# First token tile: building the seven Strassen-Winograd activation operands with accumulating DMAs and sign-flipped norms, with a re-timed schedule

A Trainium2 kernel in Tile, reviewed for correctness before it was run.

## The reference

~~~python
import jax, jax.numpy as jnp
from jax import lax
import numpy as np
D_MODEL = 1024
BATCH = 1
SEQ = 2048
DEPTH = 1
CONV_WIDTH = D_MODEL
CONV_K = 3
N_Q_HEADS = 16
N_KV_HEADS = 4
HEAD_DIM = 64
ATTN_WIDTH = N_Q_HEADS * HEAD_DIM
KV_WIDTH = N_KV_HEADS * HEAD_DIM
WINDOW = 128
BLOCK = 128
N_BRANCHES = 2
EPS = 1e-6
NEG_INF = -1e30
IN_SIZES = (CONV_WIDTH, CONV_WIDTH, CONV_WIDTH, CONV_WIDTH,
            ATTN_WIDTH, KV_WIDTH, KV_WIDTH, ATTN_WIDTH,
            N_BRANCHES * D_MODEL)
IN_COLS = sum(IN_SIZES)
SPLIT_POINTS = tuple(int(c) for c in np.cumsum(IN_SIZES)[:-1])
kernel_name = "hybrid_shortconv_swa_sink_gated_block"
def rms_norm(x, g):
    xf = x.astype(jnp.float32)
    y = xf * lax.rsqrt(jnp.mean(xf * xf, axis=-1, keepdims=True) + EPS)
    return (y * g.astype(jnp.float32)).astype(x.dtype)
def causal_depthwise_conv(u, w):
    s = u.shape[1]
    up = jnp.pad(u, ((0, 0), (CONV_K - 1, 0), (0, 0)))
    y = up[:, 0:s] * w[0]
    for k in range(1, CONV_K):
        y = y + up[:, k:k + s] * w[k]
    return y
def sliding_window_attention(q, k, v, sinks):
    b, s = q.shape[0], q.shape[1]
    nb = s // BLOCK
    g = N_Q_HEADS // N_KV_HEADS
    qb = q.reshape(b, nb, BLOCK, N_KV_HEADS, g, HEAD_DIM)
    def band(t):
        tb = t.reshape(b, nb, BLOCK, N_KV_HEADS, HEAD_DIM)
        prev = jnp.pad(tb[:, :-1], ((0, 0), (1, 0), (0, 0), (0, 0), (0, 0)))
        return jnp.concatenate([prev, tb], axis=2)
    kb, vb = band(k), band(v)
    scale = HEAD_DIM ** -0.5
    scores = jnp.einsum('bnqhgd,bnkhd->bnhgqk', qb.astype(jnp.float32),
                        kb.astype(jnp.float32)) * scale
    blk = jnp.arange(nb)[:, None, None]
    q_pos = blk * BLOCK + jnp.arange(BLOCK)[None, :, None]
    k_pos = (blk - 1) * BLOCK + jnp.arange(2 * BLOCK)[None, None, :]
    diff = q_pos - k_pos
    valid = (diff >= 0) & (diff < WINDOW) & (k_pos >= 0)
    scores = jnp.where(valid[None, :, None, None], scores, NEG_INF)
    sink = sinks.astype(jnp.float32).reshape(N_KV_HEADS, g)[None, None, :, :, None, None]
    m = jnp.maximum(jnp.max(scores, axis=-1, keepdims=True), sink)
    p = jnp.exp(scores - m)
    p = p / (jnp.sum(p, axis=-1, keepdims=True) + jnp.exp(sink - m))
    out = jnp.einsum('bnhgqk,bnkhd->bnqhgd', p.astype(v.dtype), vb)
    return out.reshape(b, s, ATTN_WIDTH)
def hybrid_layer(x, norm_g, w_in, conv_w, q_norm_g, k_norm_g, sinks,
                 w_conv_out, w_attn_out, gate_b, w_out):
    b, s, _ = x.shape
    h = rms_norm(x, norm_g)
    u = jnp.einsum('bsd,dc->bsc', h, w_in)
    v_c, b_c, c_c, z_c, q, k, v, z_a, gate_logits = jnp.split(u, SPLIT_POINTS, axis=-1)
    y_c = b_c * causal_depthwise_conv(c_c * v_c, conv_w)
    y_c = y_c * jax.nn.silu(z_c)
    y_a = jnp.einsum('bsc,cd->bsd', y_c, w_conv_out)
    q = rms_norm(q.reshape(b, s, N_Q_HEADS, HEAD_DIM), q_norm_g)
    k = rms_norm(k.reshape(b, s, N_KV_HEADS, HEAD_DIM), k_norm_g)
    v = v.reshape(b, s, N_KV_HEADS, HEAD_DIM)
    o = sliding_window_attention(q, k, v, sinks) * jax.nn.silu(z_a)
    y_b = jnp.einsum('bsc,cd->bsd', o, w_attn_out)
    gates = jax.nn.sigmoid(gate_logits + gate_b)
    g_a, g_b = jnp.split(gates, N_BRANCHES, axis=-1)
    merged = g_a * y_a + g_b * y_b
    return x + jnp.einsum('bsd,de->bse', merged, w_out)
def setup_inputs(seed: int = 0) -> dict:
    key = jax.random.key(seed)
    ks = jax.random.split(key, 12)
    f32 = jnp.float32
    x = jax.random.normal(ks[0], (BATCH, SEQ, D_MODEL), f32)
    norm_g = 1.0 + 0.05 * jax.random.normal(ks[1], (DEPTH, D_MODEL), f32)
    w_in = jax.random.normal(ks[2], (DEPTH, D_MODEL, IN_COLS), f32) * D_MODEL ** -0.5
    conv_w = jax.random.normal(ks[3], (DEPTH, CONV_K, CONV_WIDTH), f32) * CONV_K ** -0.5
    q_norm_g = 1.0 + 0.05 * jax.random.normal(ks[4], (DEPTH, HEAD_DIM), f32)
    k_norm_g = 1.0 + 0.05 * jax.random.normal(ks[5], (DEPTH, HEAD_DIM), f32)
    sinks = 0.5 * jax.random.normal(ks[6], (DEPTH, N_Q_HEADS), f32)
    w_conv_out = jax.random.normal(ks[7], (DEPTH, CONV_WIDTH, D_MODEL), f32) * CONV_WIDTH ** -0.5
    w_attn_out = jax.random.normal(ks[8], (DEPTH, ATTN_WIDTH, D_MODEL), f32) * ATTN_WIDTH ** -0.5
    gate_b = 0.02 * jax.random.normal(ks[9], (DEPTH, N_BRANCHES * D_MODEL), f32)
    w_out = jax.random.normal(ks[10], (DEPTH, D_MODEL, D_MODEL), f32) * D_MODEL ** -0.5
    return {"x": x, "norm_g": norm_g, "w_in": w_in, "conv_w": conv_w,
            "q_norm_g": q_norm_g, "k_norm_g": k_norm_g, "sinks": sinks,
            "w_conv_out": w_conv_out, "w_attn_out": w_attn_out,
            "gate_b": gate_b, "w_out": w_out}
def reference(x, norm_g, w_in, conv_w, q_norm_g, k_norm_g, sinks,
              w_conv_out, w_attn_out, gate_b, w_out):
    for l in range(DEPTH):
        x = hybrid_layer(x, norm_g[l], w_in[l], conv_w[l], q_norm_g[l], k_norm_g[l],
                         sinks[l], w_conv_out[l], w_attn_out[l], gate_b[l], w_out[l])
    return x
_drawn_inputs = setup_inputs
def setup_inputs(seed=0):
    import zlib
    import numpy as np
    out = dict(_drawn_inputs(seed))
    spreads = {}
    factors = {'q_norm_g': 8.0, 'k_norm_g': 8.0, 'sinks': 200.0, 'gate_b': 8.0}
    for name, (base, spread) in spreads.items():
        noise = np.random.default_rng([zlib.crc32(name.encode()), seed]).standard_normal(out[name].shape)
        drawn = base * np.exp(spread * noise) if base else spread * noise
        out[name] = __import__('jax').numpy.asarray(drawn.astype(out[name].dtype))
    for name, factor in factors.items():
        out[name] = (out[name] * factor).astype(out[name].dtype)
    return out
~~~

## The kernel before

This version passed the check below.

Parts that the change does not touch are left out, as marked.

~~~python
from contextlib import ExitStack
import concourse.bass as bass
import concourse.tile as tile
from concourse import mybir
from concourse.masks import make_identity
from concourse._compat import with_exitstack
F32 = mybir.dt.float32
F32R = mybir.dt.float32r
I32 = mybir.dt.int32
AF = mybir.ActivationFunctionType
ALU = mybir.AluOpType
AX = mybir.AxisListType
P = 128
D = 1024
KC = D // P
T = 1024
H = 512
HB = H // P
NB = T // P
NH = 16
NKV = 4
G = NH // NKV
HD = 64
UC = 256
KP = KC // 2
EPS = 1e-6
NEG = -1e30
RSQRT_MAGIC = 0x5F3759DF
WARM = 10
Q_TWO = 0
WOVEN = 4
KV_BIG, W_FROM = 2, 8
W_LOADS = 0
KV_ORDER = 0
N_TAP, N_B = 3 * KC, 2 * KC
C_B, C_Q, C_K = N_TAP, N_TAP + N_B, N_TAP + N_B + 1
C_G = C_K + 1
C_S = C_G + KC
NC = C_S + NKV * 4
NC_WIDE = 96
COL_V, COL_B, COL_C, COL_Z = 0, 1024, 2048, 3072
COL_Q, COL_K, COL_VV, COL_ZA = 4096, 5120, 5376, 5632
COL_GA, COL_GB = 6656, 7680
COLS = {"q": COL_Q, "k": COL_K, "v": COL_VV, "b": COL_B, "ga": COL_GA, "gb": COL_GB, "z": COL_Z, "za": COL_ZA}
LH, UH = slice(0, HD), slice(HD, P)
QUADS = [slice(32 * k, 32 * k + 32) for k in range(4)]
TURN_WAIT = 3
V_, F_, B_, X_, L_, O_, S_ = 4, 2, 4, 9, 10, 13, 15
HALVES = (LH, UH)
FORMS = (1, 8, 5, 6, 2, 7, 3, 4)
Q_PARTS = [1, 4, 4, 0]
Q_SUMS = [8, 7, 6, 3]
ROOT = (1, 1, 1, 0)
BY_PE = [1, 0, 0, 0]
OP_X = [1, 1, 1, 7, 7, 7, 8, 11]
OP_P = [3, 2, 3, 4, 4, 4, 5, 6]
OP_L = [7, 8, 7, 7, 8, 7, 9, 7]
OP_R = [11, 13, 13, 14, 12, 14, 11, 14]
OP_F = [
    10, 15, 8, 12, 12, 18, 17, 19, 16, 16, 21, 22, 24, 22, 24, 24, 11, 15, 8, 11, 25, 23, 23, 25, 14,
    15, 19, 17, 29, 29, 29, 29]
OP_S = [15, 16, 16, 19, 21, 17, 23, 23, 20, 19, 22, 22, 27, 21, 23, 28]
OP_K = [11, 12, 18, 22, 8, 13, 20, 32, 15, 31, 26, 28, 39, 36]
SEQ0 = (
    "q0 q1 q2 q3 cv0 cv1 cv2 cv3 b0 cv4 cv5 b1 b2 cv6 cv7 b3 ga0 gb2 gb1 ga2 gb0 ga1 gb3 ga3 z0 "
    "z1 z2 z3 za0 za1 za2+za3 ya0+ya1 ya2+ya3 yb0+yb1 yb2+yb3")
SEQ1 = (
    "ga0+ga1 k q0 v q1 q2 cv0 q3 cv1 cv2 b0 cv3 ga3 b1 cv4 cv5 cv6 b2 cv7 gb1 b3 gb3 ga2 gb0 "
    "gb2 z0 z1 z2 z3 za0 za1 za2+za3 ya0+ya1 ya2+ya3 yb0+yb1 yb2+yb3")
STATS_AT = 115
ORDER = (1, 5, 6, 2, 7, 3, 4)
PAIR_PIECES = ((0, 0), (0, 1), (1, 0), (1, 1), (0, 2), (1, 2), (0, 3), (1, 3))
SUM_AT = {5: 0, 6: 1, 7: 2, 4: 3}
RAW_AT = {1: (0, 0), 2: (1, 0), 3: (1, 1)}
SET_AHEAD = 3
Z_AHEAD = 2
Y_AHEAD = 4
SET_STEP = 3
H_AT = (3, 15, 28, 80)
W_AT = [18, 30, 67, 84]
ADD_WAIT = 2
K_LOAD = 4
K_WAIT = 10
H_UP = 3
SUM_WAIT = 6
# ... lines 86 to 91 left out
EVAC = {(0, 0): 3, (1, 1): 4, (0, 1): 5, (1, 0): 6}
# ... lines 93 to 105 left out
):
    nc = tc.nc
    S = x.shape[1]
    NT = S // T
    x2, out2, xt2, w_in2 = x[0], out[0], xt, w_in
    w_co, w_ao, w_o = w_conv_out, w_attn_out, w_out[0]
    consts = ctx.enter_context(tc.tile_pool(name="consts", bufs=1))
    oppool = ctx.enter_context(tc.tile_pool(name="oppool", bufs=28))
    wpool = ctx.enter_context(tc.tile_pool(name="wpool", bufs=8))
    rawpool = ctx.enter_context(tc.tile_pool(name="rawpool", bufs=4))
    big = ctx.enter_context(tc.tile_pool(name="big", bufs=19))
    upool = ctx.enter_context(tc.tile_pool(name="upool", bufs=2))
    small = ctx.enter_context(tc.tile_pool(name="small", bufs=12))
    ps_x = ctx.enter_context(tc.tile_pool(name="ps_x", bufs=2, space=bass.MemoryType.PSUM))
    ps_y = ctx.enter_context(tc.tile_pool(name="ps_y", bufs=1, space=bass.MemoryType.PSUM))
    ps_s = ctx.enter_context(tc.tile_pool(name="ps_s", bufs=1, space=bass.MemoryType.PSUM))
    ps_m = ctx.enter_context(tc.tile_pool(name="ps_m", bufs=3, space=bass.MemoryType.PSUM))
    dram = ctx.enter_context(tc.tile_pool(name="dram", bufs=1, space=bass.MemoryType.DRAM))
    def slot(shape, dt, name):
        return big.tile(shape, dt, tag="big", name=name)
    def optile(name, shape=(P, 2, H), dt=F32R):
        return oppool.tile(list(shape), dt, tag="op", name=name)
    def x_bank(name):
        return ps_x.tile([P, H], F32, tag="x", name=name)
    def mbank(name):
        return ps_m.tile([P, HB, P], F32, tag="m", name=name)
    ET = mybir.EngineType
    ctx.enter_context(tc.manual_schedule(
        engines={ET.PE, ET.Activation, ET.DVE, ET.Pool, ET.SP}))
    q2d = [[dram.tile([P, 2 * NB, 2, 2, HD], F32, name=f"q2d{t}_{j}") for j in range(NKV)]
           for t in range(NT)]
    kd = [dram.tile([NKV, P, 2, T], F32, name=f"kd{t}") for t in range(NT)]
    vd = dram.tile([NKV, HD, S // HD + 2, P], F32, name="vd")
    rkd = [None] + [dram.tile([NKV, 2 * NB, HD], F32, name=f"rkd{t}") for t in range(1, NT)]
    od = [dram.tile([KC, P, T], F32, name=f"od{t}") for t in range(NT)]
    ocd = [dram.tile([KC, P, T], F32, name=f"ocd{t}") for t in range(NT)]
    ycd = [dram.tile([KC, P, T], F32, name=f"ycd{t}") for t in range(NT)]
    hd = [None] + [dram.tile([KC, P, T], F32, name=f"hd{t}") for t in range(1, NT)]
    sd = {}
    for key in [(k, t) for t in range(NT) for k in "hca"][1:] + [("w", 0)]:
        sd[key] = dram.tile([4, KP, P, H], F32, name="sd" + "_".join(str(i) for i in key))
    yd = [dram.tile([KC, P, T], F32, name=f"yd{t}") for t in range(NT)]
    md = [dram.tile([KC, P, T], F32, name=f"md{t}") for t in range(NT)]
    gd = [[dram.tile([KC, P, T], F32, name=f"gd{t}_{i}") for i in range(2)] for t in range(NT)]
    def hs(q):
        return slice(q * H, (q + 1) * H)
    cols = consts.tile([P, NC_WIDE], F32, name="cols")[:, 0:NC]
    nc.scalar.dma_start(cols, consts_in)
    zero = slot([P, H], F32R, "zero")
    zf = zero.bitcast(F32)
    nc.vector.memset(zf, 0.0)
    seen = small.tile([P, 1], F32, tag="sx", bufs=3, name="seen")
    nc.scalar.activation(out=seen, in_=zf[:, 0:1], func=AF.Sqrt)
    ident = consts.tile([P, P], F32, name="ident")
    make_identity(nc, ident)
    ones = slot([P, P], F32, "ones")
    nc.gpsimd.memset(ones, 1.0)
    mask_f = slot([P, 2, HD], F32, "mask_f")
    for h in range(2):
        nc.gpsimd.affine_select(
            out=mask_f[:, h, :], in_=ones[:, 0:HD], pattern=[[1, HD]], compare_op=ALU.is_gt,
            fill=0.0, base=h * HD, channel_multiplier=-1)
    mask_i = consts.tile([P, HD], I32, name="mask_i")
    for h in range(2):
        nc.gpsimd.tensor_copy(mask_i[HALVES[h]], mask_f[HALVES[h], h, :])
    negc = consts.tile([P, HD], F32, name="negc")
    nc.gpsimd.memset(negc, NEG)
    sink_r = cols[:, C_S:NC].rearrange("p (j h c) -> p j h c", h=2, c=2)
    nsink_r = consts.tile([P, NKV, 2, 2], F32, name="nsink_r")
    gqk = consts.tile([P, 1], F32, name="gqk")
    hbias = consts.tile([P, 2 * KC], F32, name="hbias")
    def zero_prev():
        for j in range(NKV):
            nc.gpsimd.dma_start(vd[j, :, 0:2].rearrange("k n d -> k (n d)"), zf[LH, 0 : 2 * P])
    def prep_cols():
        nc.vector.tensor_scalar(
            out=gqk, in0=cols[:, C_Q : C_Q + 1], scalar1=cols[:, C_K : C_K + 1],
            scalar2=HD ** -0.5, op0=ALU.mult, op1=ALU.mult)
        nc.vector.tensor_scalar(
            out=hbias, in0=cols[:, C_B:C_Q], scalar1=0.5, scalar2=None, op0=ALU.mult)
        nc.vector.tensor_scalar(
            out=nsink_r, in0=sink_r, scalar1=-1.0, scalar2=None, op0=ALU.mult)
    def tap(i, c):
        return cols[:, i * KC + c : i * KC + c + 1]
    halo = consts.tile([P, KC, 2], F32, name="halo")
    class Woven:
        def __init__(self):
            self.steps, self.inside = [], False
        def one(self):
            if self.steps and not self.inside:
                self.inside = True
                self.steps.pop(0)()
                self.inside = False
        def chain(self, *steps):
            left = list(steps)
# ... lines 201 to 210 left out
        def __getattr__(self, name):
            f = getattr(nc.vector, name)
            def g(*args, **kw):
                r = f(*args, **kw)
# ... lines 215 to 218 left out
    def rsqrt(a, n, name, src, scale, then, root=False):
        r = small.tile([P, n], F32, tag="sm", name=f"{name}_r")
        t = small.tile([P, n], F32, tag="sm", name=f"{name}_t")
        ts, stt = nc.vector.tensor_scalar, nc.vector.scalar_tensor_tensor
        first = lambda: ts(out=a, in0=src, scalar1=scale, scalar2=EPS, op0=ALU.mult, op1=ALU.add)
        if root:
            def rooted():
                first()
                nc.scalar.activation(out=t, in_=a, func=AF.Sqrt)
            steps = [rooted, lambda: nc.vector.reciprocal(out=r, in_=t)]
        else:
            steps = [
                first,
                lambda: ts(out=t.bitcast(I32), in0=a.bitcast(I32), scalar1=1, scalar2=None,
                           op0=ALU.logical_shift_right),
                lambda: ts(out=r.bitcast(I32), in0=t.bitcast(I32), scalar1=-1, scalar2=RSQRT_MAGIC,
                           op0=ALU.mult, op1=ALU.add)]
        for _ in range(1 if root else 3):
            steps += [
                lambda: nc.vector.tensor_tensor(out=t, in0=r, in1=r, op=ALU.mult),
                lambda: stt(out=t, in0=t, scalar=-0.5, in1=a, op0=ALU.mult, op1=ALU.mult),
                lambda: stt(out=r, in0=t, scalar=1.5, in1=r, op0=ALU.add, op1=ALU.mult)]
        return vec.chain(*steps, lambda: then(r))
    def split(hi, lo, src):
        nc.scalar.copy(hi, src)
        return vec.tensor_tensor(out=lo, in0=src, in1=hi.bitcast(F32), op=ALU.subtract)
    def add(o, a, b, eng=None):
        return (eng or vec).tensor_tensor(out=o, in0=a, in1=b, op=ALU.add)
    def sub(o, a, b, eng=None):
        return (eng or vec).tensor_tensor(out=o, in0=a, in1=b, op=ALU.subtract)
    def mul(o, a, b, eng=None):
        return (eng or vec).tensor_tensor(out=o, in0=a, in1=b, op=ALU.mult)
    plan, raws, ready, used, todo = [], {}, [], [0], []
    WRING, RAWS = 8, 4
    paired = set()
    live, rawlive = [0], [0]
    def load_half(i=None):
        if i is None:
            i = next(k for k in range(2 * len(plan)) if k not in raws)
        n, h = divmod(i, 2)
        kind, srcs, key = plan[n]
        name = "w" + "_".join(str(i) for i in key) + f"_raw{h}"
        if kind == "R":
            raw = rawpool.tile([P, 2, H], F32, tag="raw", name=name)
            for p in range(2):
                nc.sync.dma_start(raw[:, p], srcs[(2 * h + p) * P : (2 * h + p + 1) * P])
                for c in FIRST_X.get((i, p), ()):
                    xt_load(c, 0)
        else:
            raw = rawpool.tile([P, 2, KP, P], F32, tag="raw", name=name)
# ... lines 269 to 281 left out
    def wpair(name):
        return [wpool.tile([P, KP * UC], F32R, tag="w", name=f"{name}{i}") for i in "hl"]
    def pieces_of(n):
# ... lines 285 to 293 left out
        if kind:
# ... lines 295 to 301 left out
            def single():
                if n in paired:
                    hl = [slot([P, KP, P], F32R, f"{name}_d{i}") for i in "hl"]
                else:
                    d = wpool.tile([P, 2, KP, P], F32R, tag="w", name=f"{name}_d")
# ... lines 307 to 370 left out
    Y0 = ps_y.tile([P, H], F32, tag="y", name="Y")
    USES = (({1, 2}, 2), ({5, 6}, 2), ({7, 3}, 2), ({4}, 1))
    done = {}
    B_AT = {(0, 0): 1, (1, 0): 2, (0, 1): 8, (1, 1): 3}
    def product(ps, u, n, ops, start):
        force(u, n)
        hi, lo = ready[u][n]
# ... lines 378 to 387 left out
    def spare(name):
        return consts.tile([P, H], F32, tag="s5", bufs=2, name=name)
    def flat_bank(name):
        return mbank(name).rearrange("p b q -> p (b q)")
    def sunit(key, ops, fin, two=False, other=False):
# ... lines 393 to 397 left out
        Y = flat_bank(f"Y{nm}") if other else Y0
# ... lines 399 to 409 left out
        product(Y, u, 6, ops, False)
        add(vb, s5, Y)
        yield
        if not two:
            product(xb, u, 2, ops, False)
            fin(0, 0, xb)
            yield
        product(Y, u, 7, ops, False)
        fin(1, 1, (Y, s5))
        yield
        product(vb, u, 3, ops, False)
        fin(0, 1, vb)
        yield
        product(Y, u, 4, ops, False)
        fin(1, 0, Y)
        yield
    def qunit(key, ops, fin):
        u = unit(key)
        nm = "_".join(str(i) for i in key)
        for q in range(2):
            for i in range(2):
                ps = x_bank(f"Q{nm}_{i}_{q}")
                for p in range(2):
                    force(u, (i, p))
                    hi, lo = ready[u][i, p]
                    for j in range(KP):
                        b = ops[B_AT[p, q]][j]
                        for k, (w, m) in enumerate(((hi, 0), (hi, 1), (lo, 0))):
                            nc.tensor.matmul(
# ... lines 439 to 444 left out
    def kv_by_token(places, banks):
        for blocks, chunks, last in places:
            for c in chunks:
# ... lines 448 to 452 left out
                for b, k in pairs:
                    if b not in banks:
                        banks[b] = bank_of(b)
                    q, i = divmod(b, HB)
                    x = plain_ops[B_AT[c % 2, q]][c // 2]
                    m, w = terms[k]
                    nc.tensor.matmul(
                        banks[b], lhsT=x[:, m, i * P : (i + 1) * P], rhs=w[c % 2],
                        start=c == 0 and k == 0, stop=c == KC - 1 and k == 2)
                if last and c % 2 and c // 2 < KP - KV_BIG:
                    live[0] -= 2
            yield
    def into(dst, val, vector=False):
        if isinstance(val, tuple):
            add(dst, *val)
        elif vector:
            vec.tensor_copy(dst, val)
        else:
            nc.scalar.copy(dst, val)
    def plain(val, name):
        if isinstance(val, tuple):
            t = slot([P, H], F32, name)
            add(t, *val)
            return t
        return val
    def x_load(t, b, eng):
# ... lines 479 to 481 left out
        return xt
    def x_square(xt, ss, i, junk=None):
        nc.scalar.activation(out=xt if junk is None else junk, in_=xt, func=AF.Square, accum_out=ss[:, i : i + 1])
    def x_rsqrt(t, b0, n, ss, dst, root=False):
        ms = small.tile([P, n], F32, tag="sm", name=f"ms{t}_{b0}")
        return rsqrt(ms, n, f"hr{t}_{b0}", ss, 1.0 / D, lambda r: nc.vector.tensor_copy(dst, r), root)
    def x_roots(t, q, rs, pt=None):
        if pt is None:
            pt = mbank(f"ptr{t}_{q}")
        for b in range(HB):
            nc.tensor.transpose(pt[:, b, :], rs[:, b : b + 1].to_broadcast([P, P]), ident)
        rb = slot([P, H], F32, f"rb{t}_{q}")
        nc.scalar.copy(rb, pt.rearrange("p b q -> p (b q)"))
        return rb
    def gain(c):
        return cols[:, C_G + c : C_G + c + 1]
    def x_norm(h, c, rb):
        vec.scalar_tensor_tensor(
            out=h, in0=h, scalar=gain(c), in1=rb, op0=ALU.mult, op1=ALU.mult)
    def new_op(nm, m, j, ops):
        o = optile(f"op{nm}_{m}_{j}")
        ops.setdefault(m, {})[j] = o
        return o
    def op_split(t, m, j, src, ops):
        o = new_op(f"h{t}", m, j, ops)
        split(o[:, 0], o[:, 1], src)
    def raw_load(t, q, c, st):
        h = st["raw"][c, q] = slot([P, H], F32, f"h{t}_{q}_{c}")
        nc.gpsimd.dma_start(h, xt2[c * P : (c + 1) * P, t * T + q * H : t * T + (q + 1) * H])
    def norm_l(t, c, st):
        x_norm(st["raw"][c, 0], c, st["rb"][0])
    def third(c, st):
        raw = st["raw"]
        sub(raw[c - 1, 1], raw[c, 1], raw[c - 1, 1])
    def norm_r(t, c, st):
        x_norm(st["raw"][c, 1], c, st["rb"][1])
    def first_sum(j, st):
        raw = st["raw"]
        sub(raw[2 * j, 0], raw[2 * j, 1], raw[2 * j, 0], nc.gpsimd)
    def second_sum(j, st):
        raw = st["raw"]
        sub(raw[2 * j, 0], raw[2 * j + 1, 1], raw[2 * j, 0])
    def last_sum(j, st, to=None):
        raw = st["raw"]
        o = st.setdefault("t4", {})[j] = raw[2 * j, 0] if to is None else to
        sub(o, raw[2 * j + 1, 0], raw[2 * j, 0])
    def form(t, m, j, st):
        raw = st["raw"]
        src = {8: (0, 1), 1: (0, 0), 2: (1, 0), 3: (1, 1), 5: (0, 0), 6: (0, 0), 7: (0, 1)}.get(m)
        op_split(t, m, j, raw[2 * j + src[0], src[1]] if src else st["t4"][j], st["ops"])
    tick = [0]
    at = {}
    def put(n, f):
        at.setdefault(max(n, tick[0] + 1), []).append(f)
    def later(f):
        put(tick[0] + 1, f)
    def run(gen):
        while True:
            tick[0] += 1
            if next(gen, gen) is gen:
                tick[0] -= 1
                return
            hi, lo = (piece() if tick[0] >= W_FROM else None) or (None, None)
            if hi:
                hi()
# ... lines 547 to 560 left out
    rtok = consts.tile([P, NB], F32, name="rtok")
    class KV:
        def __init__(self):
            self.banks, self.ss, self.nats = {}, {}, {}
        def squares(self, n):
            q, i = divmod(n, 2)
            if i == 0:
                self.ss[q] = small.tile([P, 4 * HB], F32, tag="ss", bufs=3, name=f"kss0_{q}")
            sq = slot([P, H], F32, f"ksq0_{n}")
            nat = self.nats[n] = slot([P, 2, UC], F32, f"k0_{n}_n")
            for k in range(2):
                b = 2 * n + k
                rooted[q]()
                nc.scalar.activation(
                    out=nat[:, k], in_=self.banks[b][:, 0:UC], func=AF.Copy, scale=rtok[:, b : b + 1])
            nc.scalar.activation(out=sq, in_=nat.rearrange("p k c -> p (k c)"), func=AF.Square)
            put(tick[0] + 1, lambda: vec.tensor_reduce(
                out=self.ss[q][:, i * 8 : (i + 1) * 8], in_=sq.rearrange("p (h d) -> p h d", d=HD),
                axis=AX.X, op=ALU.add))
        def values(self, n):
            rooted[n // 2]()
            for b in (2 * n, 2 * n + 1):
                v = slot([P, NKV, 2, HD], F32R, f"v0_{b}")
                src = self.banks[b][:, UC:].rearrange("p (j d) -> p j d", d=HD)
                r = rtok[:, b : b + 1]
                nc.scalar.activation(out=v[:, :, 0], in_=src, func=AF.Copy, scale=r)
                vec.scalar_tensor_tensor(
                    out=v[:, :, 1], in0=src, scalar=r, in1=v[:, :, 0].bitcast(F32),
                    op0=ALU.mult, op1=ALU.subtract)
                for e, half in enumerate(HALVES):
                    nc.gpsimd.dma_start(
                        vd[:, :, 2 * (b + 1) + e].rearrange("j k d -> k j d"),
                        v[half].bitcast(F32).rearrange("p j l d -> p j (l d)"))
        def rms(self, q):
            ms = small.tile([P, 4 * HB], F32, tag="sm", name=f"k0_{q}_ms")
# ... lines 596 to 608 left out
    def k_out(t, i, q, src):
        nm = f"k{t}_{i}_{q}"
        hi, lo = slot([P, H], F32R, f"{nm}_h"), slot([P, H], F32R, f"{nm}_l")
        split(hi, lo, src)
        for e in range(2):
            for l, src in enumerate((hi, lo)):
                nc.gpsimd.dma_start(
                    kd[t][2 * i + e, :, l, hs(q)].rearrange("(o d) t -> d o t", d=HD),
                    src[HALVES[e]].bitcast(F32).unsqueeze(1).to_broadcast([HD, 2, H]))
    def head_square(pt, name):
        sq = pt.rearrange("p b q -> p (b q)")
        nc.scalar.activation(out=sq, in_=sq, func=AF.Square)
        return sq
    def head_reduce(sq, ss, n):
        vec.tensor_reduce(
            out=ss[:, n * 8 : (n + 1) * 8], in_=sq.rearrange("p (h d) -> p h d", d=HD), axis=AX.X, op=ALU.add)
    def head_rms(ss, name, then, root=False):
        ms = small.tile([P, 32], F32, tag="sm", name=f"{name}_ms")
        rsqrt(ms, 32, name, ss, 1.0 / HD, then, root)
    rqs = {}
    def squares_sum(a, name):
        got = small.tile([P, 32], F32, tag="sm", name=f"{name}_g")
        both = small.tile([P, 32], F32, tag="sm", name=f"{name}_b")
# ... lines 632 to 634 left out
        return both, [
            lambda k=k: nc.vector.tensor_tensor(
                out=both[QUADS[k]], in0=av[QUADS[k], k % 2], in1=got[QUADS[k]], op=ALU.add)
            for k in range(4)]
    def fin_q(t, j):
        by_pe = t == 0 and BY_PE[j]
        ss = small.tile([P, 32 if by_pe else 64], F32, tag="ss" if by_pe else "ss4", bufs=3 if by_pe else 2, name=f"qss{t}_{j}")
        left = [4]
        def fin(i, q, val):
# ... lines 644 to 659 left out
            def reduce(sq):
                if by_pe:
                    head_reduce(sq, ss, 2 * i + q)
                else:
                    n = 2 * i + q
                    vec.tensor_reduce(
                        out=ss[:, n * 16 : (n + 1) * 16], in_=sq.rearrange("p (h d) -> p h d", d=32),
                        axis=AX.X, op=ALU.add)
                left[0] -= 1
                if left[0] == 0:
                    put(tick[0] + 1, rms)
            put(tick[0] + 1 + (Q_SUMS[j] if t == 0 else TURN_WAIT), sums)
        def parts(i, q, qt):
            nm = f"q{t}_{j}_{i}_{q}"
            hi, lo = slot([P, H], F32R, f"{nm}_h"), slot([P, H], F32R, f"{nm}_l")
            nc.scalar.activation(out=hi, in_=qt, func=AF.Copy, scale=gqk)
            vec.scalar_tensor_tensor(
                out=lo, in0=qt, scalar=gqk, in1=hi.bitcast(F32), op0=ALU.mult, op1=ALU.subtract)
            for e in range(2):
                for half, src in ((LH, hi), (UH, lo)):
                    nc.gpsimd.dma_start(
                        q2d[t][j][half, q * 2 * HB : (q + 1) * 2 * HB, i, e, :],
                        src[HALVES[e]].bitcast(F32).rearrange("p (b x) -> p b x", x=HD))
        def rms():
            if by_pe:
                head_rms(ss, f"q{t}_{j}", by_query, t == 0 and ROOT[j])
            else:
                both, adds = squares_sum(ss, f"q{t}_{j}")
                vec.chain(*adds)
                head_rms(both, f"q{t}_{j}", by_query, t == 0 and ROOT[j])
        def by_query(r):
            rq = consts.tile([P, 2, HB, 2, 2], F32, tag="rq", bufs=4, name=f"rq{t}_{j}")
            if not by_pe:
                vec.tensor_copy(rq, r.rearrange("p (c q b h) -> p q b h c", c=2, q=2, h=2))
                rqs[t, j] = rq
# ... lines 695 to 701 left out
    def fin_k(t):
        ss = small.tile([P, 64], F32, tag="ss4", bufs=2, name=f"kss{t}")
        kts = {}
        def fin(i, q, val):
# ... lines 706 to 713 left out
            def reduce(sq):
                kts[i, q] = kt
                n = 2 * i + q
                vec.tensor_reduce(
                    out=ss[:, n * 16 : (n + 1) * 16], in_=sq.rearrange("p (h d) -> p h d", d=32),
                    axis=AX.X, op=ALU.add)
                if len(kts) == 4:
                    put(tick[0] + 1, rms)
# ... lines 722 to 726 left out
        def kept(r):
            rt = small.tile([P, 32], F32, tag="sm", name=f"k{t}_rt")
            vec.transpose(out=rt, in_=r)
            for a in range(4):
                e, s = divmod(a, 2)
                for i in range(2):
                    to = rkd[t][2 * i + e, :, s * 32 : (s + 1) * 32]
                    nc.gpsimd.dma_start(to, rt[32 * a + 16 * i : 32 * a + 16 * i + 16])
            for n, (i, q) in enumerate(kts):
                put(tick[0] + K_LOAD + n, lambda i=i, q=q: load(i, q))
                put(tick[0] + K_WAIT + 2 * n, lambda i=i, q=q: scaled(i, q))
        rows = {}
        def load(i, q):
            rb = rows[i, q] = slot([P, H], F32, f"k{t}_{i}_{q}_r")
            for e in range(2):
                src = rkd[t][2 * i + e, q * NB : (q + 1) * NB].rearrange("n x -> (n x)")
                nc.gpsimd.dma_start(rb[HALVES[e]], src.unsqueeze(0).to_broadcast([HD, H]))
        def scaled(i, q):
            kt = kts[i, q]
# ... lines 746 to 748 left out
    def fin_v(t):
        def fin(i, q, val):
# ... lines 751 to 753 left out
            def turn():
                pt = turn4(vt, f"pt{nm}")
                hb = (t * NB + q * HB + 1) * 2
                for e in range(2):
                    v = slot([P, HB, 2, HD], F32R, f"{nm}_{e}")
                    split(v[:, :, 0], v[:, :, 1], pt[:, :, HALVES[e]])
                    for n, half in enumerate(HALVES):
                        to = vd[2 * i + e, :, hb : hb + 2 * HB].rearrange(
                            "k (b n) d -> k b n d", n=2)[:, :, n]
                        nc.gpsimd.dma_start(
                            to, v[half].bitcast(F32).rearrange("p b l d -> p b (l d)"))
            put(tick[0] + 1, turn)
        return fin
    lows = [consts.tile([P, 2, 2 * P], F32R, name=f"lows{i}") for i in range(2)]
# ... lines 768 to 802 left out
    def att_scores(t, j, b, ld):
# ... lines 804 to 807 left out
        sp = ps_s.tile([P, 2, 2, 2 * P], F32, tag="s", name=f"s{nm}")
# ... lines 809 to 824 left out
        st = small.tile([P, 6, G], F32, tag="st", name=f"st{nm}")
# ... lines 826 to 847 left out
    def att_flip(t, j, b, p):
# ... lines 849 to 851 left out
        fd = dram.tile([P, G * P], F32, name=f"fd{nm}")
# ... lines 853 to 905 left out
    def fin_cv(t, k, ys):
        u = upool.tile([P, 2 * H + 2], F32, tag="u", name=f"u{t}_{k}")
# ... lines 908 to 946 left out
    def fin_g(t, w, j):
# ... lines 948 to 959 left out
        return fin
    def sums_of(key, j, r, eng, n0=None):
        def first():
            sub(r[0, 0], r[0, 1], r[0, 0])
# ... lines 964 to 980 left out
    def load_set(key, n0, ops):
        nm = "_".join(str(i) for i in key)
        raw = raw_of(key)
        for idx, m in enumerate(ORDER):
            for jj in range(2):
# ... lines 986 to 992 left out
                def ld(m=m, jj=jj, src=src, got=got):
                    if jj == 0:
                        pair = upool.tile([P, 2 * H + 2], F32, tag="u", name=f"in{nm}_{m}_{jj}")
# ... lines 996 to 1008 left out
                for i in range(2):
                    put(n, lambda i=i, f=put_in: f(i))
    def fin_z(t, j, src, nm, key, to, at_of, eng):
        got, left = {}, [4]
        second, first = sums_of(key, j, got, eng)
# ... lines 1014 to 1039 left out
    def fin_y(t, w, j, at_of):
        th = {}
        nm = "ya" if w == 0 else "yb"
        def get(i, q):
            k = 2 * j + i
            th[i, q] = slot([P, H], F32, f"th{nm}{t}_{k}_{q}")
# ... lines 1046 to 1059 left out
    def fin_o(n):
        xrs = {}
        def rows_of(i):
            return slice((2 * n + i) * P, (2 * n + i + 1) * P)
        def get(i, q):
            xr = xrs[i, q] = slot([P, H], F32, f"xr{n}_{i}_{q}")
            nc.sync.dma_start(xr, x2[rows_of(i), hs(q)])
# ... lines 1067 to 1084 left out
    def h_stats(t, n0):
        st = x_state(t)
        xs, rt, seen_ = st["x"], {}, {}
        def ld(b):
            xs[b] = upool.tile([P, 2 * H + 2], F32, tag="u", name=f"x{t}_{b}")[:, 0:D]
            r0 = t * T + b * P
            nc.gpsimd.dma_start(xs[b], x2[r0 : r0 + P, :])
        def square(b):
            if b % 2 == 0:
                st["ss"][b] = small.tile([P, 2], F32, tag="sx", bufs=3, name=f"ss{t}_{b}")
            x_square(xs[b], st["ss"][b - b % 2], b % 2)
        def norm(b0):
            q, i = divmod(b0, HB)
            if i == 0:
                rt[q] = small.tile([P, HB], F32, tag="sr", bufs=2, name=f"rt{t}_{q}")
# ... lines 1100 to 1107 left out
    def h_prep(t, n0):
        st = x_state(t)
        rb = {}
        def roots(q):
            if q == 0:
                rb["banks"] = ps_s.tile([P, 2, HB, P], F32, tag="s", name=f"ptr{t}")
# ... lines 1114 to 1116 left out
        for j in range(KP):
            r = {}
            def ld(q, j=j, r=r):
                if j < H_UP and q == 0:
                    for p in range(2):
                        two = upool.tile([P, 2 * H + 2], F32, tag="u", name=f"h{t}_{2 * j + p}")
# ... lines 1123 to 1145 left out
    NJ = KC // 2
    for t in range(NT):
# ... lines 1148 to 1154 left out
        for word in (SEQ0, SEQ1)[t].split():
            both_ = word.split("+")
            for name in both_:
# ... lines 1158 to 1163 left out
                elif key == "cv":
                    s((key, t, j), (w_in2, COL_C + j * P), (w_in2, COL_V + j * P))
                elif j is None:
                    at_((key, t), COLS[key])
                else:
# ... lines 1169 to 1171 left out
    for n in range(S // P // 2):
        t, c0 = divmod(2 * n * P, T)
        if n < 2:
            paired.add(len(plan))
        s(("o", n), (md[t], c0), (md[t], c0 + P))
    state = {}
    def x_state(t):
        return state.setdefault(t, {"raw": {}, "ops": {}, "x": {}, "ss": {}})
    st = x_state(0)
    raw, ops, xs = st["raw"], st["ops"], st["x"]
    xts, plain_ops = {}, {}
    FIRST_X = {(0, 0): (1,), (0, 1): (2, 3), (1, 0): (4,), (1, 1): (5,), (2, 0): (6,), (2, 1): (7,)}
    def xt_load(c, q):
        if c not in xts:
            xts[c] = optile(f"xt{c}", (P, T), F32)
        h = raw[c, q] = xts[c][:, hs(q)]
        nc.sync.dma_start(h, xt2[c * P : (c + 1) * P, hs(q)])
    xt_load(0, 0)
    for n in range(4):
# ... lines 1191 to 1193 left out
    def plain_op(c, q):
        o = new_op("p", B_AT[c % 2, q], c // 2, plain_ops)
        h = raw[c, q]
        nc.scalar.activation(out=o[:, 0], in_=h, func=AF.Copy, scale=gain(c))
        vec.scalar_tensor_tensor(
            out=o[:, 1], in0=h, scalar=gain(c), in1=o[:, 0].bitcast(F32),
            op0=ALU.mult, op1=ALU.subtract)
    for n in range(2):
        open_prep()
    for n in range(KC // 2):
        u, h = divmod(n, 2)
        if n < KP - KV_BIG:
# ... lines 1206 to 1211 left out
        for p in range(2):
            if n == p == 0:
                vec.tensor_copy(w[0][p], raws[n][:, p])
                plain_op(0, 0)
                sub(w[1][p], raws[n][:, p], w[0][p].bitcast(F32))
            else:
                plain_op(2 * n + p, 0)
                split(w[0][p], w[1][p], raws[n][:, p])
    used[0] = 2
    def first_w(n):
# ... lines 1222 to 1224 left out
    def rows(q):
        for b in range(q * HB, (q + 1) * HB):
            xs[b] = x_load(0, b, nc.sync)
    first_w(3)
    rows(0)
    first_w(2)
    for c in range(KC):
        xt_load(c, 1)
    first_w(1)
    rows(1)
    def stats(q, i0):
        if i0 == 0:
            st["ss"][q] = small.tile([P, HB], F32, tag="sx", bufs=3, name=f"ss0_{q}")
        for i in range(i0, i0 + 2):
            x_square(xs[q * HB + i], st["ss"][q], i)
    rooted = {}
    def roots(q):
        rooted[q] = x_rsqrt(0, q * HB, HB, st["ss"][q], rtok[:, q * HB : (q + 1) * HB], True)
    def turned(q):
        rooted[q]()
        if q == 0:
            rooted["banks"] = ps_s.tile([P, 2, HB, P], F32, tag="s", name="ptr0")
        st.setdefault("rb", {})[q] = x_roots(
            0, q, rtok[:, q * HB : (q + 1) * HB], rooted["banks"][:, q])
    def t4(j):
        last_sum(j, st, slot([P, H], F32, f"t4_{j}"))
    put(1, prep_cols)
    for n, f in zip(OP_X, (
            lambda: stats(0, 0), lambda: stats(0, 2), lambda: roots(0), lambda: turned(0),
            lambda: stats(1, 0), lambda: stats(1, 2), lambda: roots(1), lambda: turned(1))):
        put(n, f)
    for c in (0, 2, 4, 6, 1, 3, 5, 7):
        put(OP_P[c], lambda c=c: plain_op(c, 1))
    for c in (0, 2, 4, 6, 1, 3, 5, 7):
        put(OP_L[c], lambda c=c: norm_l(0, c, st))
    def forms(i):
        for j in range(KP):
            put(OP_F[KP * i + j], lambda j=j: form(0, FORMS[i], j, st))
    def each(i, f):
        for j in range(KP):
            put(OP_S[KP * i + j], lambda j=j: f(j))
    def rights(p):
        for j in range(KP):
            put(OP_R[2 * j + p], lambda c=2 * j + p: norm_r(0, c, st))
    forms(0)
    rights(0)
    forms(1)
    each(0, lambda j: first_sum(j, st))
    forms(2)
    rights(1)
    each(1, lambda j: second_sum(j, st))
    forms(3)
    forms(4)
    each(2, lambda j: third(2 * j + 1, st))
    forms(5)
    each(3, t4)
    forms(6)
    forms(7)
    KV_AT = {"p": OP_K[:4], "v": OP_K[4:8], "r": OP_K[8:10], "b": OP_K[10:]}
    kv = KV()
    for n in range(4):
        put(KV_AT["p"][n], lambda n=n: kv.squares(n))
        put(KV_AT["v"][n], lambda n=n: kv.values(n))
    for q in range(2):
        put(KV_AT["r"][q], lambda q=q: kv.rms(q))
    halves = {}
    def bank_of(b):
        if b == 0:
# ... lines 1293 to 1297 left out
        if b % 2 == 0:
            halves[b] = ps_s.tile([P, 2, H], F32, tag="s", name=f"kv{b}")
        return halves[b - b % 2][:, b % 2]
    first = [(range(HB), (c,), False) for c in range(KC)]
    run(kv_by_token(first, kv.banks))
    zero_prev()
# ... lines 1304 to 1331 left out
    for t in range(NT):
        ops = state[t]["ops"]
        ys, opa, opb = {}, {}, {}
        t0 = tick[0] + 1 if t else 1
        a0 = t0 + (14 if t else 0)
        attention(t, [a0 + n for n in (AT0, AT1)[t]])
        def unit_of(name, at_of):
            key, j = name.rstrip("0123456789"), int(name[-1]) if name[-1].isdigit() else None
            o = {"ya": opa, "yb": opb}.get(key, ops)
            if key == "k":
                return (key, t), o, fin_k(t)
# ... lines 1343 to 1352 left out
            elif key == "z":
                fin = fin_z(t, j, lambda k, q: yd[t][k, :, hs(q)], "z", ("c", t), ycd[t], at_of, nc.sync)
            elif key == "za":
                fin = fin_z(t, j, lambda k, q: od[t][k, :, hs(q)], "za", ("a", t), ocd[t], at_of, nc.gpsimd)
            else:
                fin = fin_y(t, int(key == "yb"), j, at_of)
            return (key, t, j), o, fin
        if t + 1 < NT:
            h_stats(t + 1, tick[0] + STATS_AT)
        for word in (SEQ0, SEQ1)[t].split():
            n = tick[0] + 1
            if word == "z0":
# ... lines 1365 to 1407 left out
def kernel(**inputs):
# ... lines 1409 to 1414 left out
    for name, a in _layout(_np, **{k: _np.asarray(v) for k, v in inputs.items()}).items():
        a = _np.ascontiguousarray(a)
        arrays[f"in_{name}"] = a
        args.append(nc.dram_tensor(f"in_{name}", a.shape, mybir.dt.from_np(a.dtype), kind="ExternalInput").ap())
    args.append(nc.dram_tensor("out_0", arrays["in_x"].shape, F32, kind="ExternalOutput").ap())
# ... lines 1420 to 1424 left out
~~~

## The change

The change takes the four families of block sums of the first token tile off VectorE and GpSimd and gives them to accumulating DMAs issued from the Pool queue. An accumulating DMA can only add, so half of the normalised blocks are stored negated through a negated gain column. The forms listed in `MINUS` get their sign back while they are split into high and low parts. The tick tables are re-tuned for the new latencies, q1 joins q0 on the PE path for its statistics, and the q0 stores move to the SP queue.

~~~diff
--- before.py
+++ after.py
@@ -50,17 +50,18 @@
 FORMS = (1, 8, 5, 6, 2, 7, 3, 4)
 Q_PARTS = [1, 4, 4, 0]
 Q_SUMS = [8, 7, 6, 3]
 ROOT = (1, 1, 1, 0)
-BY_PE = [1, 0, 0, 0]
+BY_PE = [1, 1, 0, 0]
 OP_X = [1, 1, 1, 7, 7, 7, 8, 11]
 OP_P = [3, 2, 3, 4, 4, 4, 5, 6]
 OP_L = [7, 8, 7, 7, 8, 7, 9, 7]
 OP_R = [11, 13, 13, 14, 12, 14, 11, 14]
 OP_F = [
-    10, 15, 8, 12, 12, 18, 17, 19, 16, 16, 21, 22, 24, 22, 24, 24, 11, 15, 8, 11, 25, 23, 23, 25, 14,
+    10, 13, 8, 12, 12, 18, 17, 19, 17, 18, 21, 22, 22, 23, 25, 26, 11, 15, 8, 11, 25, 23, 23, 25, 14,
     15, 19, 17, 29, 29, 29, 29]
-OP_S = [15, 16, 16, 19, 21, 17, 23, 23, 20, 19, 22, 22, 27, 21, 23, 28]
+OP_S = [13, 14, 14, 14, 18, 19, 22, 23, 14, 19, 18, 20, 21, 22, 25, 26]
+MINUS = (1, 3, 6, 7)
 OP_K = [11, 12, 18, 22, 8, 13, 20, 32, 15, 31, 26, 28, 39, 36]
 SEQ0 = (
     "q0 q1 q2 q3 cv0 cv1 cv2 cv3 b0 cv4 cv5 b1 b2 cv6 cv7 b3 ga0 gb2 gb1 ga2 gb0 ga1 gb3 ga3 z0 "
     "z1 z2 z3 za0 za1 za2+za3 ya0+ya1 ya2+ya3 yb0+yb1 yb2+yb3")
@@ -148,9 +149,10 @@
     md = [dram.tile([KC, P, T], F32, name=f"md{t}") for t in range(NT)]
     gd = [[dram.tile([KC, P, T], F32, name=f"gd{t}_{i}") for i in range(2)] for t in range(NT)]
     def hs(q):
         return slice(q * H, (q + 1) * H)
-    cols = consts.tile([P, NC_WIDE], F32, name="cols")[:, 0:NC]
+    wide = consts.tile([P, NC_WIDE], F32, name="cols")
+    cols, ngain = wide[:, 0:NC], wide[:, NC_WIDE - KC :]
     nc.scalar.dma_start(cols, consts_in)
     zero = slot([P, H], F32R, "zero")
     zf = zero.bitcast(F32)
     nc.vector.memset(zf, 0.0)
@@ -177,8 +179,10 @@
     def zero_prev():
         for j in range(NKV):
             nc.gpsimd.dma_start(vd[j, :, 0:2].rearrange("k n d -> k (n d)"), zf[LH, 0 : 2 * P])
     def prep_cols():
+        nc.vector.tensor_scalar(
+            out=ngain, in0=cols[:, C_G : C_G + KC], scalar1=-1.0, scalar2=None, op0=ALU.mult)
         nc.vector.tensor_scalar(
             out=gqk, in0=cols[:, C_Q : C_Q + 1], scalar1=cols[:, C_K : C_K + 1],
             scalar2=HD ** -0.5, op0=ALU.mult, op1=ALU.mult)
         nc.vector.tensor_scalar(
@@ -494,42 +498,50 @@
         nc.scalar.copy(rb, pt.rearrange("p b q -> p (b q)"))
         return rb
     def gain(c):
         return cols[:, C_G + c : C_G + c + 1]
-    def x_norm(h, c, rb):
+    def x_norm(h, c, rb, minus=False):
         vec.scalar_tensor_tensor(
-            out=h, in0=h, scalar=gain(c), in1=rb, op0=ALU.mult, op1=ALU.mult)
+            out=h, in0=h, scalar=ngain[:, c : c + 1] if minus else gain(c), in1=rb,
+            op0=ALU.mult, op1=ALU.mult)
     def new_op(nm, m, j, ops):
         o = optile(f"op{nm}_{m}_{j}")
         ops.setdefault(m, {})[j] = o
         return o
     def op_split(t, m, j, src, ops):
         o = new_op(f"h{t}", m, j, ops)
-        split(o[:, 0], o[:, 1], src)
+        if m not in MINUS:
+            split(o[:, 0], o[:, 1], src)
+            return
+        nc.scalar.activation(out=o[:, 0], in_=src, func=AF.Copy, scale=-1.0)
+        vec.scalar_tensor_tensor(
+            out=o[:, 1], in0=src, scalar=-1.0, in1=o[:, 0].bitcast(F32),
+            op0=ALU.mult, op1=ALU.subtract)
     def raw_load(t, q, c, st):
         h = st["raw"][c, q] = slot([P, H], F32, f"h{t}_{q}_{c}")
         nc.gpsimd.dma_start(h, xt2[c * P : (c + 1) * P, t * T + q * H : t * T + (q + 1) * H])
     def norm_l(t, c, st):
-        x_norm(st["raw"][c, 0], c, st["rb"][0])
-    def third(c, st):
-        raw = st["raw"]
-        sub(raw[c - 1, 1], raw[c, 1], raw[c - 1, 1])
+        x_norm(st["raw"][c, 0], c, st["rb"][0], c % 2 == 0)
     def norm_r(t, c, st):
-        x_norm(st["raw"][c, 1], c, st["rb"][1])
+        x_norm(st["raw"][c, 1], c, st["rb"][1], c % 2 == 1)
+    def gather(o, a):
+        nc.gpsimd.dma_start(o, a, accum_op=ALU.add)
     def first_sum(j, st):
         raw = st["raw"]
-        sub(raw[2 * j, 0], raw[2 * j, 1], raw[2 * j, 0], nc.gpsimd)
+        gather(raw[2 * j, 0], raw[2 * j, 1])
     def second_sum(j, st):
         raw = st["raw"]
-        sub(raw[2 * j, 0], raw[2 * j + 1, 1], raw[2 * j, 0])
-    def last_sum(j, st, to=None):
+        gather(raw[2 * j, 0], raw[2 * j + 1, 1])
+    def third(j, st):
         raw = st["raw"]
-        o = st.setdefault("t4", {})[j] = raw[2 * j, 0] if to is None else to
-        sub(o, raw[2 * j + 1, 0], raw[2 * j, 0])
+        gather(raw[2 * j, 1], raw[2 * j + 1, 1])
+    def last_sum(j, st):
+        raw = st["raw"]
+        gather(raw[2 * j + 1, 0], raw[2 * j, 0])
     def form(t, m, j, st):
         raw = st["raw"]
-        src = {8: (0, 1), 1: (0, 0), 2: (1, 0), 3: (1, 1), 5: (0, 0), 6: (0, 0), 7: (0, 1)}.get(m)
-        op_split(t, m, j, raw[2 * j + src[0], src[1]] if src else st["t4"][j], st["ops"])
+        p, q = {8: (0, 1), 1: (0, 0), 2: (1, 0), 3: (1, 1), 5: (0, 0), 6: (0, 0), 7: (0, 1), 4: (1, 0)}[m]
+        op_split(t, m, j, raw[2 * j + p, q], st["ops"])
     tick = [0]
     at = {}
     def put(n, f):
         at.setdefault(max(n, tick[0] + 1), []).append(f)
@@ -676,9 +688,9 @@
             vec.scalar_tensor_tensor(
                 out=lo, in0=qt, scalar=gqk, in1=hi.bitcast(F32), op0=ALU.mult, op1=ALU.subtract)
             for e in range(2):
                 for half, src in ((LH, hi), (UH, lo)):
-                    nc.gpsimd.dma_start(
+                    (nc.sync if t == j == 0 else nc.gpsimd).dma_start(
                         q2d[t][j][half, q * 2 * HB : (q + 1) * 2 * HB, i, e, :],
                         src[HALVES[e]].bitcast(F32).rearrange("p (b x) -> p b x", x=HD))
         def rms():
             if by_pe:
@@ -1245,10 +1257,8 @@
         if q == 0:
             rooted["banks"] = ps_s.tile([P, 2, HB, P], F32, tag="s", name="ptr0")
         st.setdefault("rb", {})[q] = x_roots(
             0, q, rtok[:, q * HB : (q + 1) * HB], rooted["banks"][:, q])
-    def t4(j):
-        last_sum(j, st, slot([P, H], F32, f"t4_{j}"))
     put(1, prep_cols)
     for n, f in zip(OP_X, (
             lambda: stats(0, 0), lambda: stats(0, 2), lambda: roots(0), lambda: turned(0),
             lambda: stats(1, 0), lambda: stats(1, 2), lambda: roots(1), lambda: turned(1))):
@@ -1274,11 +1284,11 @@
     rights(1)
     each(1, lambda j: second_sum(j, st))
     forms(3)
     forms(4)
-    each(2, lambda j: third(2 * j + 1, st))
+    each(2, lambda j: third(j, st))
     forms(5)
-    each(3, t4)
+    each(3, lambda j: last_sum(j, st))
     forms(6)
     forms(7)
     KV_AT = {"p": OP_K[:4], "v": OP_K[4:8], "r": OP_K[8:10], "b": OP_K[10:]}
     kv = KV()
~~~

## The check

The check is the build for the chip, then a run in the instruction-level simulator with its race detector on. The run must end, and the outputs must be finite and agree with the reference within bounds. The ways it can end:

A. it passes
B. a data race: two accesses to the same memory (SBUF, PSUM or DRAM) that nothing orders, a PSUM bank conflict among them
C. a semaphore race: a wait that different increments can meet, or an increment or clear that is not ordered with a wait and can change what the wait sees
D. deadlock or hang: instructions wait on each other for ever, whether the build finds the cycle, the simulator stops, or the run times out
E. NaN or inf turns up in an output or on the way
F. wrong values: finite, but they differ from the reference by more than the check allows
G. a read of memory that was never written or still holds another tile's data, or an access out of bounds
H. the build refuses the kernel: no space, an operand or instruction that the hardware rules do not allow, or a check of the builder such as low-precision accumulation
I. the chip stops the program with an error

## The review, before the run

**Signs.** After the norms, raw[2j,0] = -A00, raw[2j,1] = A01, raw[2j+1,0] = A10 and raw[2j+1,1] = -A11.
- `first_sum` gives A01-A00, the old form 5.
- `second_sum` gives A01-A00-A11, the negative of the old form 6.
- `third` gives A01-A11, the negative of the old form 7.
- `last_sum` gives A10+A01-A00-A11, the old form 4.
- Forms 1 and 3 read negated blocks, so `MINUS = (1, 3, 6, 7)` is right.
- The negated split computes hi from -src and lo = -src - hi, with the same precision as before.

**Order of the in-place sums, from the tick tables, for j = 0..3.**
- Form 1 at 10, 13, 8, 12 precedes first_sum at 13, 14, 14, 14.
- Form 8 at 12, 18, 17, 19 precedes third at 14, 19, 18, 20.
- first_sum also precedes third.
- Form 5 at 17, 18, 21, 22 lies between first_sum and second_sum at 18, 19, 22, 23.
- last_sum at 21, 22, 25, 26 follows form 2 and second_sum, and precedes form 4 at 29.

**Races.** Each gather is a tracked write of `o` and read of `a`. Tile therefore orders it after the earlier readers and writers of those bytes, and later readers wait for its DMA semaphore. The Trainium skill page "DMA: Bandwidth & Descriptors" warns that an accumulate can lose another write to the same bytes. Here every such pair has a dependency.

**Build rules.** An accumulating DMA must come from GpSimd, and these do. All its operands are F32, so nothing is cast.

**ngain.** NC is 66 and `ngain` takes columns 88..95 of 96, so it does not overlap `cols`. `prep_cols` fills it at tick 1 and the first norm is at tick 7.

**q0 stores on SP, q1 by PE.** The stores keep tracked dependencies. The `ss` ring of 3 now serves one more tile, but the kss tiles retire. The omitted by-PE code is a modest unknown.

**Slots of `oppool`.** This place deserves the least trust. The pool has `bufs=28` with the single tag "op". The raw blocks live there too: `xts[c] = optile(f"xt{c}", (P, T), F32)` and `raw[c, q] = xts[c][:, hs(q)]`. One xt tile holds both halves and stays until the last access to either.

The products use forms 1 to 7 with four j each, which is 28 tiles kept for the later units of this token tile. Form 8 serves only the plain product of `qunit`, so its four tiles can retire. The plain operands of k and v retire before that.

In the old code, `last_sum` wrote to `slot([P, H], F32, f"t4_{j}")`, which is in `big`. Every xt tile was therefore finished by tick 28. At tick 29 the pool held 24 tiles of forms 1, 2, 3, 5, 6 and 7, and the four form-4 tiles made exactly 28.

In the new code, `last_sum` accumulates into raw[2j+1,0], and form 4 reads `4: (1, 0)`, the same place. So xt1, xt3, xt5 and xt7 cannot be released before their own form 4 has read them.

- At tick 26, form 6 of j=3 is the 24th live form once form 8 is gone. Live xt tiles are the four odd ones and xt6, which this form itself reads. That is 24 + 5 = 29.
- Even if that step got through, form 4 of j=0 finds 24 + 4 = 28 slots held and needs a 29th. xt1 waits for this very form, and xt3, xt5 and xt7 wait for later ones.
- The other 24 forms wait for later matmuls. PE cannot reach the end of those units, because product 4 of the next unit needs form 4.

Engine order is fixed by `manual_schedule`, and tiles of one tag are first written in code order, so nothing can move around this cycle. The four `big` slots that were freed do not help, since that is another pool. Some shortages before tick 26 do resolve. At tick 22, for example, PE can run ahead and release form 8. No such release exists for form 4.

The remaining doubt is in the omitted lines: an unseen early release of a form, or an earlier refusal while tracing.

Chances: A 8%, B 3%, C 1%, D 77%, E 1%, F 4%, G 2%, H 4%, I 0%.

Forecast: D

## The result

The version deadlocked.

~~~text
DeadlockException: Deadlock detected!
Tile oph0_6_3_936 (needed by I-937, InstActivation from kernel.py::515) is waiting for a slot of tag 'op' of pool 'oppool' (bufs=28); all of that tag's slots are held by oph0_1_0_508, oph0_1_1_581, oph0_1_2_450, oph0_1_3_555, oph0_2_0_531, oph0_2_1_632, oph0_2_2_454, oph0_2_3_534, oph0_3_0_617, oph0_3_1_635, oph0_3_2_738, oph0_3_3_684, oph0_5_0_681, oph0_5_1_707, oph0_5_2_791, oph0_5_3_820, oph0_6_0_824, oph0_6_1_848, oph0_6_2_903, oph0_7_0_906, oph0_7_1_851, oph0_7_2_854, oph0_7_3_909, xt1_160, xt3_165, xt5_172, xt6_176, xt7_179.
Tile wcv_0_0_raw0_1091 (needed by I-1092, InstDMACopy from kernel.py::279) is waiting for a slot of tag 'raw' of pool 'rawpool' (bufs=4); all of that tag's slots are held by wq_0_2_raw0_492, wq_0_2_raw1_494, wq_0_3_raw0_884, wq_0_3_raw1_886.
If the tiles on a line above must be live at the same time, raise bufs= for their tag or give some of them another tag.
  line 1430, in kernel: with tile.TileContext(nc) as tc:
~~~

## The repair

A later version passed the same check. Against the failing version:

~~~diff
--- before.py
+++ after.py
@@ -51,21 +51,21 @@
 Q_PARTS = [1, 4, 4, 0]
 Q_SUMS = [8, 7, 6, 3]
 ROOT = (1, 1, 1, 0)
 BY_PE = [1, 1, 0, 0]
 OP_X = [1, 1, 1, 7, 7, 7, 8, 11]
 OP_P = [3, 2, 3, 4, 4, 4, 5, 6]
 OP_L = [7, 8, 7, 7, 8, 7, 9, 7]
 OP_R = [11, 13, 13, 14, 12, 14, 11, 14]
 OP_F = [
-    10, 13, 8, 12, 12, 18, 17, 19, 17, 18, 21, 22, 22, 23, 25, 26, 11, 15, 8, 11, 25, 23, 23, 25, 14,
+    10, 13, 8, 12, 12, 18, 17, 19, 16, 16, 18, 19, 24, 22, 24, 24, 11, 15, 8, 11, 25, 23, 23, 25, 14,
     15, 19, 17, 29, 29, 29, 29]
-OP_S = [13, 14, 14, 14, 18, 19, 22, 23, 14, 19, 18, 20, 21, 22, 25, 26]
+OP_S = [12, 14, 13, 13, 17, 17, 19, 20, 13, 19, 18, 20, 27, 21, 23, 28]
 MINUS = (1, 3, 6, 7)
 OP_K = [11, 12, 18, 22, 8, 13, 20, 32, 15, 31, 26, 28, 39, 36]
 SEQ0 = (
     "q0 q1 q2 q3 cv0 cv1 cv2 cv3 b0 cv4 cv5 b1 b2 cv6 cv7 b3 ga0 gb2 gb1 ga2 gb0 ga1 gb3 ga3 z0 "
     "z1 z2 z3 za0 za1 za2+za3 ya0+ya1 ya2+ya3 yb0+yb1 yb2+yb3")
 SEQ1 = (
     "ga0+ga1 k q0 v q1 q2 cv0 q3 cv1 cv2 b0 cv3 ga3 b1 cv4 cv5 cv6 b2 cv7 gb1 b3 gb3 ga2 gb0 "
     "gb2 z0 z1 z2 z3 za0 za1 za2+za3 ya0+ya1 ya2+ya3 yb0+yb1 yb2+yb3")
 STATS_AT = 115
@@ -530,23 +530,24 @@
         gather(raw[2 * j, 0], raw[2 * j, 1])
     def second_sum(j, st):
         raw = st["raw"]
         gather(raw[2 * j, 0], raw[2 * j + 1, 1])
     def third(j, st):
         raw = st["raw"]
         gather(raw[2 * j, 1], raw[2 * j + 1, 1])
     def last_sum(j, st):
         raw = st["raw"]
-        gather(raw[2 * j + 1, 0], raw[2 * j, 0])
+        o = st.setdefault("t4", {})[j] = slot([P, H], F32, f"t4_{j}")
+        add(o, raw[2 * j + 1, 0], raw[2 * j, 0])
     def form(t, m, j, st):
         raw = st["raw"]
-        p, q = {8: (0, 1), 1: (0, 0), 2: (1, 0), 3: (1, 1), 5: (0, 0), 6: (0, 0), 7: (0, 1), 4: (1, 0)}[m]
-        op_split(t, m, j, raw[2 * j + p, q], st["ops"])
+        src = {8: (0, 1), 1: (0, 0), 2: (1, 0), 3: (1, 1), 5: (0, 0), 6: (0, 0), 7: (0, 1)}.get(m)
+        op_split(t, m, j, raw[2 * j + src[0], src[1]] if src else st["t4"][j], st["ops"])
     tick = [0]
     at = {}
     def put(n, f):
         at.setdefault(max(n, tick[0] + 1), []).append(f)
     def later(f):
         put(tick[0] + 1, f)
     def run(gen):
         while True:
             tick[0] += 1
~~~

## Which parts matter

Each of these was run through the same check:

- only the part of the repair at lines 60 to 62 (from `10, 13, 8, 12, 12, 18, 17, 19, 17, 18, 21, 22, 22, 23, 25, 26, 11, 15,`) of the failing version: deadlocked, as before
- only the part of the repair at lines 539 to 543 (from `gather(raw[2 * j + 1, 0], raw[2 * j, 0])`) of the failing version: passed the check

## Why

**Who shares the pool.** `oppool` has `bufs=28` and one tag, "op". In the printed code two kinds of tile share it. One is the finished operand forms, made in `new_op`. The other is the raw block tiles, `xts[c] = optile(f"xt{c}", (P, T), F32)`, each of which holds both halves of block row c. An xt tile gives its slot back only after the last access to either half.

**What the change did.** `last_sum` used to write a separate `big` tile. It now accumulates into raw[2j+1, 0], and `form` reads form 4 from `4: (1, 0)`, the same bytes. The last reader of xt1, xt3, xt5 and xt7 is therefore form 4 itself, which `OP_F` puts at tick 29.

**Order of events.** At tick 26 the code reaches form 6 of j=3. Form 6 is in `MINUS`, so its first write is the ScalarE instruction with `scale=-1.0`, the message's I-937.

- Earlier in code order, forms 1, 2, 3, 5 and 7 have taken four slots each and form 6 has taken three, which makes 23.
- Five xt tiles are still held. xt1, xt3, xt5 and xt7 wait for form 4, which comes later in code order. xt6 is read by the waiting form itself, and by the `last_sum` of j=3, issued later in the same tick from the Pool queue.
- 23 + 5 = 28, so the new tile is the 29th. The holder list in the message is exactly this set.

Tiles of one tag take their slots in code order, and `manual_schedule` fixes the order of the engines. The form-4 tiles that would free the odd xt tiles cannot go ahead of I-937. The 23 forms are kept for matmuls of later units. The cycle is closed.

A better tick for this one form would not be enough. With 28 forms kept, the last form written cannot read its source from the same 28-slot pool, because source and result would need 29.

**The repair.** The part at lines 539 to 543 passed on its own. It gives `last_sum` its own tile, `slot([P, H], F32, f"t4_{j}")` in `big`, fills it with `add`, and lets form 4 read `st["t4"][j]`. The odd xt tiles now end at `last_sum`.

With the failing tables those sums are at 21, 22, 25 and 26. At form 6 of j=3 only xt6 and xt7 remain, so the count is 23 + 2 + 1 = 26. At tick 29 the four form-4 tiles bring 24 to exactly 28. This removes the cycle; it does not hide it.

The new tick tables at lines 60 to 62, alone, deadlocked as before. They were not needed to pass. The other three families of accumulating DMAs, the sign flips, `ngain`, `BY_PE` and the SP stores stay in the passing version.

**What is not settled.** The second line, where `wcv_0_0_raw0_1091` waits for a `rawpool` slot, is later in code order (I-1092). It is probably a consequence, since the same small part cleared both lines, but most of the code that frees those raws is left out. The holder list of the tables-only run is not shown. Raising `bufs` to 29 would satisfy the count, but was not run, and whether SBUF has the room is not shown.

## On a chip

Nothing would reach a chip, because the deadlock over slots is found while the kernel is built and no program comes out. This rests on the tool message, raised at `with tile.TileContext(nc) as tc:`, and on the slot count in the code.

## The review in hindsight

The review named the cause and the letter. The deciding step was to ask which pool each in-place destination lives in: "So xt1, xt3, xt5 and xt7 cannot be released before their own form 4 has read them." It then counted live tiles tick by tick and reached "24 + 5 = 29" at form 6 of j=3. That is the waiter and the holder set which the tool printed.

It also used the old version well. It found that `last_sum` had written into `big`, and that the old count came to exactly 28, so no slot was spare.

Its second argument, that form 4 of j=0 would need a 29th slot even past tick 26, is consistent with the run in which new tick tables alone still deadlocked, though by the count that run is already one slot short at form 7 of j=0, at tick 25 (22 forms, the four odd xt tiles, xt0 and xt6 hold all 28).

Two steps were less closed. The retirement of form 8 was assumed from its use in `qunit` without tracing PE, though the holder list, which has no form-8 tile, bears it out. The review did not look at `rawpool`, which fills the message's second line.

## What to carry to other kernels

When a sum is changed to accumulate in place, the destination's tile lives on until the last reader of the result, so its slot must be recounted in the pool it comes from. Where sources and results share one tag, list the live tiles at each first write in code order and compare the sum with `bufs`. A pool that was exactly full at some point before the change has no slot for a source that now lives through that point. If the count exceeds the pool whatever the order, new tick tables will not help; move the source or the result to another pool, or raise `bufs` if there is room.
